# A change to a kernel

A Trainium2 kernel in raw Bass. Each change is traced through the code before it is run; then its result is given, and at the end why.

## The inputs

From the reference program:

~~~python
D_MODEL = 1024
BATCH = 1
SEQ = 512
DEPTH = 2
EXPAND = 2
D_MIX = EXPAND * D_MODEL
D_CONV = D_MIX // 2
D_RET = D_MIX - D_CONV
CONV_GROUPS = 8
CONV_K = 3
RET_HEADS = 8
RET_HEAD_DIM = D_RET // RET_HEADS
CHUNK = 128
ROPE_BASE = 10000.0
NORM_EPS = 1e-6
IN_COLS = 4 * D_CONV + 4 * D_RET
N_META = 16
EPS = 1e-6
SSD_D_INNER = 2 * D_MODEL
SSD_HEAD_DIM = 64
SSD_HEADS = SSD_D_INNER // SSD_HEAD_DIM
SSD_GROUPS = 8
SSD_HPG = SSD_HEADS // SSD_GROUPS
SSD_STATE = 128
SSD_CONV = 4
SSD_CHUNK = 128
SSD_CONV_DIM = SSD_D_INNER + 2 * SSD_GROUPS * SSD_STATE
SSD_IN_DIM = SSD_D_INNER + SSD_CONV_DIM + SSD_HEADS
MLA_HEADS = 16
MLA_NOPE = 64
MLA_ROPE = 32
MLA_V = 64
MLA_QK = MLA_NOPE + MLA_ROPE
MLA_Q_RANK = 384
MLA_KV_RANK = 256
MLA_IN_DIM = MLA_Q_RANK + MLA_KV_RANK + MLA_ROPE
ROPE_THETA = 10000.0
ATTN_BLOCK = 128
D_FF = 4 * D_MODEL
N_SSD_LAYERS = (DEPTH + 1) // 2
N_MLA_LAYERS = DEPTH // 2
_drawn_inputs = setup_inputs
def setup_inputs(seed=0):
    out = dict(first_inputs(seed))
    for name, value in second_inputs(seed + 1).items():
        if name != "x":
            out[name + "_2"] = value
    return out
def setup_inputs(seed=0):
    import zlib
    import numpy as np
    out = dict(_drawn_inputs(seed))
    spreads = {}
    factors = {'ln_mix_2': 3.541,
     'ln_mlp_2': 3.41,
     'ssd_conv_b_2': 3.505,
     'ssd_norm_2': 5.149,
     'mla_q_a_norm_2': 8.0,
     'mla_kv_a_norm_2': 8.0,
     'mla_q_norm_2': 8.0,
     'mla_k_norm_2': 8.0,
     'ssd_d_2': 4.262}
    for name, (base, spread) in spreads.items():
        noise = np.random.default_rng([zlib.crc32(name.encode()), seed]).standard_normal(out[name].shape)
        drawn = base * np.exp(spread * noise) if base else spread * noise
        out[name] = __import__('jax').numpy.asarray(drawn.astype(out[name].dtype))
    for name, factor in factors.items():
        out[name] = (out[name] * factor).astype(out[name].dtype)
    return out
~~~

## The kernel

This version passes the check below. Parts that the changes do not touch are left out, as marked.

~~~python
import numpy as np
import concourse.bass as bass
from concourse import mybir
from concourse.alu_op_type import AluOpType as ALU
F32 = mybir.dt.float32
F32R = mybir.dt.float32r
BF16 = mybir.dt.bfloat16
I32 = mybir.dt.int32
ACT = mybir.ActivationFunctionType
AX_X = mybir.AxisListType.X
AX_XY = mybir.AxisListType.XY
P = 128
# ... lines 13 to 29 left out
U_DT = LAYERS1 * LAYER1
U_SSD = U_DT + 1
U_SSD_OUT = U_SSD + GROUPS * GROUP
# ... lines 33 to 40 left out
LEAD = 3
# ... lines 42 to 70 left out
SIGNALS = (
# ... lines 72 to 81 left out
    "dt_scaled", "dt_a", "dt_v", "dt_turned", "dt_end", "lifted", "z_in", "z2",
# ... lines 83 to 91 left out
Q = 88
NC = L // Q
HG = 4
HC = 64 * HG
STATES = NC - 1
# ... lines 97 to 114 left out
class Memory:
    def __init__(self, nc, ins, out):
        self.nc, self.ins, self.out = nc, ins, out
        self.S = {name: nc.alloc_semaphore("s_" + name) for name in SIGNALS}
# ... lines 119 to 132 left out
        self.ident = self.sbuf("ident", [P, P])
# ... lines 134 to 150 left out
        self.psum = nc.alloc_psum_tensor("psum", [P, 8, 512], F32)
        self.scale = self.sbuf("scale", [P, L])
# ... lines 153 to 171 left out
        self.dte = self.sbuf("dte", [P, NC, 32], at=ssq_at + 2 * L)
        self.part = self.sbuf("part", [P, 2, L])
        self.cdec = self.sbuf("cdec", [P, 2, L - Q])
        self.flat_xdt = self.sbuf("flat_xdt", [P, NC * HC], at=self.top)
        self.xdt = self.sbuf("xdt", [P, NC, HC])
# ... lines 177 to 183 left out
        self.dt_tok, self.neg_a = self.sbuf("dt_tok", [P, NC, 32]), self.sbuf("neg_a", [P, NC, 32])
        self.fall = self.sbuf("fall", [P, NC, 32])
# ... lines 186 to 240 left out
def sync_program(g, e):
    S = g.S
    for u in range(UNITS):
# ... lines 244 to 246 left out
        if u == 1:
            for i in range(4):
                sync_x(g, e, i)
            for to, name in ((g.ident, "ident"), (g.ident16, "ident16"), (g.mask_t, "mask_t"),
# ... lines 251 to 257 left out
    S = g.S
# ... lines 259 to 263 left out
    S = g.S
# ... lines 265 to 270 left out
def pe_unit(g, e, u, bank, x, c0=0, width=(HALF, HALF), plan=None, m=P):
# ... lines 272 to 282 left out
    S = g.S
# ... lines 284 to 291 left out
    S = g.S
# ... lines 293 to 296 left out
        for u, bank in zip(units, banks):
# ... lines 298 to 304 left out
    S = g.S
# ... lines 306 to 314 left out
def pe_head(g, e, l, f):
    S = g.S
# ... lines 317 to 343 left out
    for j in range(SEQ // P):
        mm = e.transpose(g.psum[:, 7, P * j:P * j + P], g.v_t[:, P * j:P * j + P], g.ident[:, :])
# ... lines 346 to 349 left out
    e.wait_ge(S["k_rot"], t + 1)
    for j in range(SEQ // P):
        if j == 2:
            e.wait_ge(S["k_read"], t + 1)
            e.wait_ge(S["w_lo"], u + 6)
            pe_unit(g, e, u + 5, 1, x, META, (SEQ,)).then_inc(S["unit"], 1)
        if 4 * t + j >= 2:
            e.wait_ge(S["decayed"], 4 * t + j - 1)
        e.matmul(g.psum[:, 4 + j % 2, 0:WIDE1[j]], g.k[:, P * j:P * j + P], g.q[:, P * j:SEQ],
                 start=True, stop=True).then_inc(S["scores"], 1)
    e.wait_ge(S["w_lo"], u + 7)
    pe_unit(g, e, u + 6, 2, x, META, (SEQ,)).then_inc(S["unit"], 1)
    e.wait_ge(S["v"], t + 1)
    if t:
        e.wait_ge(S["ret_y"], t)
    for j in range(SEQ // P):
        e.wait_ge(S["decayed"], 4 * t + j + 1)
        mm = e.matmul(g.psum[:, 6, P * j:SEQ], g.v[:, j, :], g.s[:, OFF1[j]:OFF1[j] + WIDE1[j]],
                      start=j == 0, stop=j == 3)
    mm.then_inc(S["ret"], 1)
    e.wait_ge(S["c"], t + 1)
    e.wait_ge(S["w_lo"], u + 8)
    pe_unit(g, e, u + 7, 3, x, META, (SEQ,)).then_inc(S["unit"], 1)
    if t == 0:
        e.wait_ge(S["ones_r"], 1)
    e.wait_ge(S["ret_hi"], t + 1)
    e.matmul(g.psum[:, 7, :], g.ones_r[:, :], g.sq_parts[:, 0, 0:SEQ], start=True, stop=False)
    e.wait_ge(S["ret_lo"], t + 1)
    e.matmul(g.psum[:, 7, :], g.ones_r[:, :], g.sq_parts[:, 1, 0:SEQ], start=False,
             stop=True).then_inc(S["ret_total"], 1)
def pe_out1(g, e, l):
    S = g.S
    for m in range(KT):
        u = l * LAYER1 + HEADS1 * ITER1 + 2 * m
        x = (g.mix_hi, g.mix_lo)
        j = m % 2
        if l * KT + m >= 2:
            e.wait_ge(S["o_sq"], l * KT + m - 1)
        e.wait_ge(S["mix"], 16 * l + 15)
        e.wait_ge(S["w_lo"], u + 1)
        pe_unit(g, e, u, j, x, META, (SEQ,),
                [(n, n, j, n == 0, False) for n in range(8)]).then_inc(S["unit"], 1)
        e.wait_ge(S["w_lo"], u + 2)
        pe_unit(g, e, u + 1, j, x, META, (SEQ,), [(n, KT + n, j, False, False) for n in range(7)])
        e.wait_ge(S["mix"], 16 * l + 16)
        pe_unit(g, e, u + 1, j, x, META, (SEQ,),
                [(7, 2 * KT - 1, j, False, True)]).then_inc(S["unit"], 1)
def pe_post(g, e, l):
    S = g.S
    e.wait_ge(S["ossq"], (l + 1) * KT - 1)
    e.matmul(g.psum[:, 6, :], g.ones[:, :], g.ssq[:, 0:SEQ], start=True, stop=False)
    e.wait_ge(S["o_sq"], (l + 1) * KT)
    e.matmul(g.psum[:, 6, :], g.ones[:, :], g.square[:, 1, 0:SEQ], start=False,
             stop=True).then_inc(S["post_total"], 1)
def pe_dt(g, e):
    pe_units_behind_norm(g, e, 2, (U_DT, U_SSD), (4, 0), True)
def pe_dt_turn(g, e):
    S = g.S
    e.wait_ge(S["dt_v"], DT_ROWS)
    for j in range(NC):
        e.transpose(g.psum[0:Q, 6, 32 * j:32 * j + 32], g.square[0:32, 0, Q * j:Q * j + Q],
                    g.ident[0:32, 0:32])
    for j in range(NC):
        mm = e.transpose(g.psum[0:Q, 7, 32 * j:32 * j + 32], g.y2[0:32, 1, Q * j:Q * j + Q],
                         g.ident[0:32, 0:32])
    mm.then_inc(S["dt_turned"], 1)
# ... lines 416 to 422 stand in the diff
    u = U_SSD + GROUP * grp + i
    bank = (0, 2, 0, 2, 0, 0)[i]
    if blocks[0] == 0:
        if i == 0 and grp:
            e.wait_ge(S["z_in"], 2 * grp)
        if i == 1 and grp:
            e.wait_ge(S["state"], STEPS_OF_STATE * grp)
        if i == 1 and grp >= 2:
            e.wait_ge(S["mean"], rs_group(grp - 2))
        if 2 <= i < 5:
            e.wait_ge(S["lifted"], 4 * grp + i - 1)
        if i == 5:
            e.wait_ge(S["z_in"], 2 * grp + 1)
        e.wait_ge(S["w_lo"], u + 1)
    mm = pe_unit(g, e, u, bank, (g.h_hi, g.h_lo), plan=[(k, k, bank, k == 0, k == 7) for k in blocks])
    if blocks[-1] == KT - 1:
        mm.then_inc(S["unit"], 1)
def pe_ssd_b_turn(g, e, grp):
    S = g.S
# ... lines 442 to 450 stand in the diff
    mm.then_inc(S["b_turned"], 1)
def pe_ssd_cb(g, e, grp):
    S = g.S
    e.wait_ge(S["silu"], 4 * grp + 2)
    e.wait_ge(S["lifted"], 4 * grp + 4)
    for j in range(NC):
        at = slice(Q * j, Q * j + Q)
        mm = e.matmul(g.flat(2 * 512 + 248 + Q * j, Q)[0:Q], g.bt[:, at], g.ct[:, grp % 2, at],
                      start=True, stop=True)
    mm.then_inc(S["cb_sum"], 1)
def pe_ssd_x_turn(g, e, grp, c):
    S = g.S
    if c == 0:
        if grp:
            e.wait_ge(S["skip"], 2 * grp)
        else:
            e.wait_ge(S["dt_scaled"], 1)
        e.wait_ge(S["silu"], 4 * grp + 3)
    else:
        e.wait_ge(S["cb"], grp + 1)
        e.wait_ge(S["silu"], 4 * grp + 4)
    for j in range(NC):
        mm = e.transpose(g.flat((4, 2)[c] * 512 + 128 + P * j, P)[0:Q],
                         g.xs[:, 2 * grp + c, Q * j:Q * j + Q], g.ident[:, :])
    mm.then_inc(S["x_turned"], 1)
def pe_ssd_states(g, e, grp):
    S = g.S
    e.wait_ge(S["bt2"], grp + 1)
    e.wait_ge(S["xdt"], 4 * grp + 4)
    for j in range(STATES):
        mm = e.matmul(g.flat(2 * 512 + HC * j, HC), g.btt[0:Q, j, :], g.xdte[0:Q, j, :], start=True,
                      stop=True)
    mm.then_inc(S["states_sum"], 1)
def pe_ssd_a(g, e, grp, c):
    S = g.S
# ... lines 486 to 491 stand in the diff
        by, rows = g.sel[0:96, n + h:n + h + 1].to_broadcast([96, 64]), slice(64 * h, 64 * h + 64)
        e.matmul(g.flat(6 * 512 + 248 + Q, HALF - Q)[rows], by, g.rows[0:96, Q:HALF], start=True, stop=True)
        mm = e.matmul(g.flat(7 * 512, HALF)[rows], by, g.rows[0:96, HALF:L], start=True, stop=True)
    mm.then_inc(S["a_row"], 1)
def pe_ssd_state_y(g, e, grp, c):
    S = g.S
    if c == 0:
        e.wait_ge(S["state"], STEPS_OF_STATE * (grp + 1))
    else:
        e.wait_ge(S["skip"], 2 * grp + 1)
    for j in range(1, NC):
        mm = e.matmul(g.flat(4 * 512 + 248 + Q * j, Q), g.state[:, j - 1, P * c:P * c + P],
                      g.ct[:, grp % 2, Q * j:Q * j + Q], start=True, stop=True)
    mm.then_inc(S["c_state"], 1)
def pe_ssd_mask(g, e, grp, h):
    S = g.S
    n = HG * grp + h
    if h % 2 == 0:
        e.wait_ge(S["decay1"], n // 2 + 1)
    else:
        e.wait_ge(S["decay2"], n)
    for half in range(2):
        e.matmul(g.flat(6 * 512 + 248 + HALF * half, HALF)[0:Q], g.sel[0:96, n:n + 1].to_broadcast([96, Q]),
                 g.rows[0:96, HALF * half:HALF * half + HALF], start=True, stop=False)
        mm = e.matmul(g.flat(6 * 512 + 248 + HALF * half, HALF)[0:Q], g.ident16[0:Q, 0:Q],
                      g.mask_t[0:Q, 0:Q].unsqueeze(1).to_broadcast([Q, NC // 2, Q]), start=False,
                      stop=True)
    mm.then_inc(S["masked"], 1)
def pe_ssd_y(g, e, grp, h):
    S = g.S
    n, row = HG * grp + h, 64 * (h % 2)
    if h % 2 == 0:
        e.wait_ge(S["state_y"], 2 * grp + h // 2 + 1)
    e.wait_ge(S["weighted"], n + 1)
    for j in range(NC):
        mm = e.matmul(g.flat(4 * 512 + 248 + Q * j, Q)[row:row + 64], g.xdt[0:Q, j, 64 * h:64 * h + 64],
                      g.part[0:Q, h % 2, Q * j:Q * j + Q], start=True, stop=True)
    mm.then_inc(S["y_part"], 1)
def pe_ssd_total(g, e, grp, bank):
    S = g.S
    e.wait_ge(S["y_sq_hi"], grp + 1)
    e.wait_ge(S["y_sq_lo"], grp + 1)
    for half in range(2):
        for c in (1, 0):
            mm = e.matmul(g.psum[:, bank + half, 0:HALF], g.ones_r[:, :],
                          g.square_r[:, c, HALF * half:HALF * half + HALF], start=c == 1, stop=c == 0)
    mm.then_inc(S["group_total"], 1)
def pe_ssd_setup(g, e, grp):
    pe_ssd_unit(g, e, grp, 4, range(4))
    if grp == 0:
        pe_dt_end(g, e)
    pe_ssd_unit(g, e, grp, 4, range(4, 8))
    pe_ssd_b_turn(g, e, grp)
    pe_ssd_cb(g, e, grp)
    pe_ssd_unit(g, e, grp, 5, range(4))
    pe_ssd_x_turn(g, e, grp, 0)
    pe_ssd_x_turn(g, e, grp, 1)
    pe_ssd_unit(g, e, grp, 5, range(4, 8))
    pe_ssd_a(g, e, grp, 0)
    pe_ssd_states(g, e, grp)
    pe_ssd_mask(g, e, grp, 0)
OUT_UNITS = [(0, 0), (1, 0), (0, 1), (1, 1), (2, 0), (3, 0), (2, 1), (3, 1)]
OUT_UNITS += [(m, half) for m in range(4, KT) for half in range(2)]
OUT_BANKS = (0, 2, 4, 6, 0, 2, 4, 2)
def ssd_out_done(m):
    return U_SSD_OUT + OUT_UNITS.index((m, 1)) + 1
def pe_ssd_out(g, e, m, half, tiles=range(KT)):
    S = g.S
    u, bank = U_SSD_OUT + OUT_UNITS.index((m, half)), OUT_BANKS[m]
# ... lines 561 to 579 left out
    S = g.S
# ... lines 581 to 585 left out
    for grp in range(GROUPS):
# ... lines 587 to 634 left out
    S = g.S
# ... lines 636 to 642 left out
    S = g.S
# ... lines 644 to 668 left out
    S = g.S
# ... lines 670 to 702 left out
    S = g.S
# ... lines 704 to 710 left out
        bank = 4 + (5 * half + i) % 4
# ... lines 712 to 723 left out
    S = g.S
# ... lines 725 to 742 left out
    S = g.S
# ... lines 744 to 751 left out
    bank = 2 + half
# ... lines 753 to 761 left out
    S = g.S
# ... lines 763 to 779 left out
def pe_turn_p(g, e, i):
    S = g.S
# ... lines 782 to 788 left out
    for j in range(t + 1):
        e.transpose(g.psum[:, 6, P * j:P * j + P], p[:, META + P * j:META + P * j + P], g.ident[:, :])
    to = g.psum[:, 4, 0:P] if t == QT - 1 else g.psum[:, 6, P * (t + 1):P * (t + 2)]
    e.transpose(to, p[:, 0:P], g.ident[:, :]).then_inc(S["p_turned"], 1)
def pe_times_v(g, e, i):
    S = g.S
# ... lines 795 to 807 left out
def pe_out_turn(g, e, pair):
    S = g.S
# ... lines 810 to 814 left out
    for t in range(QT):
        mm = e.transpose(g.psum[:, 1, P * t:P * t + P], g.out2[:, pair % 2, t, :], g.ident[:, :])
# ... lines 817 to 824 left out
    S = g.S
    u, bank = U_MLA_OUT + m, MLA_BANKS[m]
# ... lines 827 to 898 left out
def act_split(g, e, u):
    S = g.S
    e.wait_ge(S[f"load{u % 2}"], 16 * (u // 2 + 1))
    if u >= 4:
        e.wait_ge(S["unit"], u - 3)
    e.activation(g.w_hi[:, u % 4, :], g.w_raw[:, u % 2, :], ACT.Copy).then_inc(S["w_hi"], 1)
def act_rsqrt(g, e, n, mean, rinv):
    S = g.S
# ... lines 907 to 909 left out
    e.activation(rinv, rinv, ACT.Exp, scale=-0.5).then_inc(S["rinv0"], 1)
def act_norm_tile(g, e, n, m):
    S = g.S
    c = columns(n)
    e.activation(g.h_hi[:, m, c], g.resid[:, m, c], ACT.Copy,
                 scale=g.gain(n, m)).then_inc(S["h_hi"], 1)
# ... lines 916 to 919 left out
        e.wait_ge(S["sq_sum"], n * (KT - 1) + m - 1)
    e.activation(g.square[:, m % 2, c], g.resid[:, m, c], ACT.Square).then_inc(S["sq"], 1)
def act_norm(g, e, n):
    c = columns(n)
    e.preload_act_table_set("natural_log_exp_and_others")
    act_rsqrt(g, e, RS_NORM[n], g.mean[:, c], g.scale[:, c])
def act_tables(g, e):
    S = g.S
    for n, t in enumerate((g.cos, g.sin)):
        e.wait_ge(S["angle"], n + 1)
        e.activation(t[:, :], t[:, :], ACT.Sin).then_inc(S["trig"], 1)
def act_head(g, e, l, f):
    S = g.S
    t = l * HEADS1 + f
    u = l * LAYER1 + f * ITER1
    T = slice(META, L)
    if t:
        e.wait_ge(S["decayed"], 4 * t)
    e.dma_start(g.decay[:, :], g.ins["decay"][f]).then_inc(S["decay"], 16)
    if f:
        act_split(g, e, u + LEAD)
    act_split(g, e, u + 1 + LEAD)
    act_split(g, e, u + 2 + LEAD)
    act_split(g, e, u + 3 + LEAD)
    e.wait_ge(S["v_turned"], t + 1)
    e.activation(g.v[:, :, :], g.psum[:, 7, :], ACT.Copy).then_inc(S["v"], 1)
    act_split(g, e, u + 4 + LEAD)
    act_split(g, e, u + 5 + LEAD)
    act_split(g, e, u + 6 + LEAD)
    e.wait_ge(S["cz_in"], t + 1)
    e.activation(g.cz[:, :], g.cz[:, :], ACT.Silu).then_inc(S["cz"], 1)
    e.wait_ge(S["conv_y"], t + 1)
    e.activation(g.mix_hi[:, f, T], g.y[:, 0, :], ACT.Copy).then_inc(S["mix_hi"], 1)
    act_split(g, e, u + 7 + LEAD)
    e.wait_ge(S["ret"], t + 1)
    e.activation(g.sq_parts[:, 0, 0:SEQ], g.psum[:, 6, :], ACT.Square).then_inc(S["ret_hi"], 1)
    e.activation(g.square[:, 0, 0:SEQ], g.psum[:, 6, :], ACT.Square).then_inc(S["ret_sq"], 1)
    e.wait_ge(S["rz_in"], t + 1)
    e.activation(g.rz[:, :], g.rz[:, :], ACT.Silu).then_inc(S["rz"], 1)
    act_rsqrt(g, e, rs_head(l, f), g.mean[:, 0:SEQ], g.rinv[:, 0:SEQ])
    e.wait_ge(S["mix_y"], t + 1)
    e.activation(g.mix_hi[:, KT + f, T], g.y[:, 1, :], ACT.Copy).then_inc(S["mix_hi"], 1)
def act_out1(g, e, l):
    S = g.S
    for m in range(KT):
        j = m % 2
        u = l * LAYER1 + HEADS1 * ITER1 + 2 * m
        act_split(g, e, u + LEAD)
        act_split(g, e, u + 1 + LEAD)
        e.wait_ge(S["unit"], u + 2)
        e.activation(g.o[:, m, :], g.psum[:, j, :], ACT.Copy,
                     scale=g.col("post", l * KT + m)).then_inc(S["o"], 1)
        if l * KT + m >= 2:
            e.wait_ge(S["ossq"], l * KT + m - 1)
        e.activation(g.square[:, j, 0:SEQ], g.psum[:, j, :], ACT.Square).then_inc(S["o_sq"], 1)
def act_post(g, e, l):
    S = g.S
    e.preload_act_table_set("natural_log_exp_and_others")
    act_rsqrt(g, e, rs_post(l), g.mean[:, 0:SEQ], g.rinv[:, 0:SEQ])
    if l == LAYERS1 - 1:
        e.wait_ge(S["meta"], 16)
    for m in range(KT):
        if m == 4:
            act_split(g, e, (l + 1) * LAYER1 + LEAD)
        e.wait_ge(S["resid"], l * KT + m + 1)
        act_norm_tile(g, e, l + 1, m)
# ... lines 986 to 992 stand in the diff
    e.activation(g.part[:, 1, :], g.part[:, 0, :], ACT.Exp).then_inc(S["dt_a"], 1)
    e.wait_ge(S["dt_v"], 5)
    e.activation(g.y2[:, 0, :], g.flat_xdt[:, 0:L], ACT.Ln).then_inc(S["dt_a"], 1)
# ... lines 996 to 1002 stand in the diff
    return (g.bt[:, :], g.ct[:, grp % 2, :], g.xs[:, 2 * grp, :], g.xs[:, 2 * grp + 1, :])[i]
def act_ssd_silus(g, e, grp):
    S = g.S
    if grp:
        for c in range(2):
            z = g.zs[:, 2 * (grp - 1) + c, :]
            e.wait_ge(S["z_in"], 2 * (grp - 1) + c + 1)
            e.activation(z, z, ACT.Silu).then_inc(S["z2"], 1)
    if grp < GROUPS:
        for i in range(4):
            t = ssd_channels(g, grp, i)
            e.wait_ge(S["conv2"], 4 * grp + i + 1)
            e.activation(t, t, ACT.Silu).then_inc(S["silu"], 1)
def act_ssd_squares(g, e, grp):
    S = g.S
    for c in range(2):
        e.wait_ge(S["gated"], 2 * grp + c + 1)
        e.activation(g.square[:, c, :], g.group_out(grp, c), ACT.Square).then_inc(S["y_sq"], 1)
def act_ssd_squares_high(g, e, grp):
    S = g.S
    e.wait_ge(S["y_sq_sum"], grp + 1)
    e.activation(g.square_r[:, 1, :], g.square[:, 0, :], ACT.Copy).then_inc(S["y_sq_hi"], 1)
def act_ssd_setup(g, e, grp):
    S = g.S
    act_split(g, e, U_SSD + GROUP * grp + 4 + LEAD)
    e.wait_ge(S["b_turned"], grp + 1)
    e.activation(g.btt[0:Q, :, :], g.flat(6 * 512 + 128, P * STATES)[0:Q], ACT.Copy).then_inc(S["bt2"], 1)
    act_split(g, e, U_SSD + GROUP * grp + 5 + LEAD)
    if grp:
        act_ssd_squares(g, e, grp - 1)
        act_ssd_squares_high(g, e, grp - 1)
def act_ssd_decays_from_start(g, e, grp, c):
    S = g.S
    e.wait_ge(S["a_row"], 2 * grp + c + 1)
    if grp:
        e.wait_ge(S["with_skip"], 2 * (grp - 1) + c + 1)
    e.activation(g.cdec[:, c, :], g.flat(6 * 512 + 248 + Q, L - Q), ACT.Exp).then_inc(S["decay1"], 1)
def act_ssd_decays(g, e, grp, h):
    S = g.S
    n = HG * grp + h
    at = 6 * 512 + 248
    if n == 0:
        e.wait_ge(S["dt_v"], DT_ALL)
    if n >= 2:
        e.wait_ge(S["y_part"], n - 1)
    if h == 0:
        act_ssd_decays_from_start(g, e, grp, 0)
    if h == 2 and grp:
        act_ssd_high(g, e, grp - 1)
    e.wait_ge(S["masked"], n + 1)
    for j in range(NC):
        a = e.activation(g.part[0:Q, h % 2, Q * j:Q * j + Q], g.flat(at + Q * j, Q)[0:Q], ACT.Exp,
                         bias=g.neg_a[0:Q, j, n:n + 1])
    a.then_inc(S["decay2"], 1)
def act_ssd_high(g, e, grp):
    S = g.S
    for c in range(2):
        e.wait_ge(S["group_y"], 2 * grp + c + 1)
        e.activation(g.mix_hi[:, 2 * grp + c, :], g.group_out(grp, c), ACT.Copy).then_inc(S["mix2_hi"], 1)
# ... lines 1062 to 1071 stand in the diff
        for h in range(HG):
            if h == 0:
                act_split(g, e, U_SSD + GROUP * (grp + 1) + LEAD)
            act_ssd_decays(g, e, grp, h)
            if h == 1:
                if grp:
                    act_rsqrt(g, e, rs_group(grp - 1), g.mean[:, 0:L], g.rinv[:, 0:L])
                act_ssd_decays_from_start(g, e, grp, 1)
            if h and (grp < GROUPS - 1 or h < HG - 1):
                act_split(g, e, U_SSD + GROUP * (grp + 1) + h + LEAD)
        act_ssd_silus(g, e, grp + 1)
        if grp < GROUPS - 1:
            act_ssd_setup(g, e, grp + 1)
    act_ssd_squares(g, e, GROUPS - 1)
    act_ssd_squares_high(g, e, GROUPS - 1)
    e.preload_act_table_set("natural_log_exp_and_others")
    act_rsqrt(g, e, rs_group(GROUPS - 1), g.mean[:, 0:L], g.rinv[:, 0:L])
    act_ssd_high(g, e, GROUPS - 1)
    for u in range(U_SSD_OUT + 6, U_SSD_OUT + 10):
        act_split(g, e, u)
    act_add(g, e, ADD_SSD, 0, 3)
    act_add(g, e, ADD_SSD, 1, 3)
    for m in range(2, KT):
        first = U_SSD_OUT + (8 + m if m < 4 else 2 * m + 4)
        for u in range(first, min(first + (1 if m < 4 else 2), U_MLP0 + LEAD)):
            act_split(g, e, u)
        act_add(g, e, ADD_SSD, m, 3)
def act_add(g, e, count, m, norm):
    if norm is not None:
        e.wait_ge(g.S["add"], count + m + 1)
        act_norm_tile(g, e, norm, m)
def act_mlp(g, e, which):
    S = g.S
    units, count, norm = ((U_MLP0, ADD_MLP0, 3), (U_MLP1, ADD_MLP1, 5))[which]
    c = columns(norm)
    act_norm(g, e, norm)
    for qi in range(QUARTERS):
        q = QUARTERS * which + qi
        for m in range(KT):
            n = q * KT + m + 1
            act_split(g, e, units + 2 * KT * qi + m + LEAD)
            e.wait_ge(S["relu"], n)
            if n > 2:
                e.wait_ge(S["hidden"], n - 2)
            e.activation(g.scaled[:, m % 2, c], g.square[:, m % 2, c],
                         ACT.Square).then_inc(S["relu_sq"], 1)
            e.activation(g.mix_hi[:, m, c], g.square[:, m % 2, c],
                         ACT.Square).then_inc(S["hidden_hi"], 1)
        for m in range(KT):
            u = units + 2 * KT * qi + KT + m
            if u + LEAD < UNITS:
                act_split(g, e, u + LEAD)
            act_add(g, e, count + qi * KT, m, 4 if which == 0 and qi == QUARTERS - 1 else None)
def act_latent(g, e):
    S = g.S
    e.dma_start(g.table[:, :], g.ins["rope_table"]).then_inc(S["table"], 16)
    act_norm(g, e, 4)
    for c in range(2):
        act_split(g, e, U_KV + c + LEAD)
        e.wait_ge(S["lat"], c + 1)
        e.activation(g.square[:, c, :], g.lat[:, c, :], ACT.Square).then_inc(S["lat_sq"], 1)
    act_split(g, e, U_KPE + LEAD)
    e.wait_ge(S["kpe_in"], 1)
    e.activation(g.ksq[64:96, :], g.p[64:96, 0, :], ACT.Square).then_inc(S["kpe_sq"], 1)
    act_rsqrt(g, e, rs_latent(0), g.mean[:, 0:L], g.rinv[:, 0:L])
    for c in range(2):
        e.wait_ge(S["lat_scaled"], c + 1)
        e.activation(g.mix_hi[:, 3 + c, :], g.scaled[:, c, :], ACT.Copy).then_inc(S["lat_hi"], 1)
    for c in range(3):
        act_split(g, e, U_Q + c + LEAD)
# ... lines 1142 to 1150 left out
def act_v(g, e, half):
    S = g.S
    act_split(g, e, U_V[half] + LEAD)
# ... lines 1154 to 1164 left out
    S = g.S
# ... lines 1166 to 1170 left out
def act_pair_keys(g, e, pair):
    S = g.S
# ... lines 1173 to 1180 left out
    for h in range(2):
        rows = slice(64 * h, 64 * h + 64)
        e.activation(halves(g.k2[0:64, pair % 2, h, :]), g.both(2)[rows], ACT.Copy,
                     scale=g.col("k_norm", 1, rows)).then_inc(S["k_raw"], 1)
def act_pair_rsqrt(g, e, pair, h):
    act_rsqrt(g, e, rs_qk(pair, h), g.norms(g.mean2, h), g.norms(g.rinv2[pair % 2], h))
def act_exp(g, e, i):
    S = g.S
# ... lines 1189 to 1194 left out
    e.activation(g.p[:, i % 2, 0:KEYS[t]], g.flat(at, KEYS[t]), ACT.Exp, bias=g.neg_top[:, n:n + 1],
                 scale=g.q_scale(pair, h, t),
                 accum_out=g.total[:, pair % 2, c:c + 1]).then_inc(S["exp2"], 1)
def act_copy_pt_meta(g, e, i):
    S = g.S
# ... lines 1200 to 1204 left out
    S = g.S
# ... lines 1206 to 1212 left out
    S = g.S
    e.wait_ge(S["out_turned"], pair + 1)
    e.activation(g.mix_hi[:, KT + pair, META:L], g.psum[:, 1, :], ACT.Copy).then_inc(S["mix3_hi"], 1)
def act_mla(g, e):
# ... lines 1217 to 1220 left out
    act_split(g, e, U_PAIRS[0] + LEAD)
    act_v(g, e, 1)
    act_split(g, e, U_PAIRS[1] + LEAD)
# ... lines 1224 to 1226 left out
    for i in range(ALL_STEPS):
# ... lines 1228 to 1238 left out
        elif n == 2:
            act_split(g, e, U_MLA_OUT + LEAD)
        if pair and n == 3:
            act_pair_out(g, e, pair - 1)
            if pair + 1 < PAIRS:
                act_split(g, e, U_PAIRS[pair + 1] + LEAD)
# ... lines 1245 to 1250 left out
def act_mla_out(g, e):
    for m in range(KT):
        if m:
            act_split(g, e, U_MLA_OUT + m + LEAD)
        act_add(g, e, ADD_MLA, m, 5)
def scalar_program(g, e):
    S = g.S
# ... lines 1258 to 1260 left out
    act_split(g, e, 0)
    act_split(g, e, 1)
    e.wait_ge(S["cols"], 16)
    for m in range(KT):
        if m == 2:
            act_split(g, e, 2)
        if m == 4:
            act_split(g, e, 3)
# ... lines 1269 to 1286 left out
def dve_mean(g, e, total, scale, mean):
    out = halves(mean) if len(total.shape) == 3 else mean
    e.tensor_scalar(out, total, scale, EPS, ALU.mult, ALU.add).then_inc(g.S["mean"], 1)
def dve_newton(g, e, n, mean, y):
    S = g.S
# ... lines 1292 to 1300 left out
    S = g.S
# ... lines 1302 to 1306 left out
def dve_norm(g, e, n):
    S = g.S
# ... lines 1309 to 1312 left out
    dve_newton(g, e, RS_NORM[n], g.mean[:, c], g.scale[:, c])
# ... lines 1314 to 1316 left out
def dve_scaled_tables(g, e, l):
    S = g.S
    r = g.scale[:, META:L]
# ... lines 1320 to 1322 left out
def dve_scale2(g, e, l):
    S = g.S
    r = g.scale[:, META:L]
# ... lines 1326 to 1328 left out
    S = g.S
# ... lines 1330 to 1336 left out
    S = g.S
# ... lines 1338 to 1346 left out
    S = g.S
# ... lines 1348 to 1362 left out
    S = g.S
# ... lines 1364 to 1370 left out
    S = g.S
# ... lines 1372 to 1383 left out
def dve_values(g, e, l, f):
    S = g.S
# ... lines 1386 to 1389 left out
    e.tensor_tensor(g.v_t[:, :], g.psum[:, 2, :], g.scale[:, META:L], ALU.mult).then_inc(S["v_t"], 1)
def dve_head(g, e, l, f):
    S = g.S
# ... lines 1393 to 1395 left out
    r = g.scale[:, T]
# ... lines 1397 to 1453 left out
    e.wait_ge(S["ret_total"], t + 1)
    dve_mean(g, e, g.psum[:, 7, :], 1.0 / P, g.mean[:, 0:SEQ])
    dve_newton(g, e, rs_head(l, f), g.mean[:, 0:SEQ], g.rinv[:, 0:SEQ])
    y = g.y[:, 1, :]
    e.tensor_tensor(y, g.psum[:, 6, :], g.rinv[:, 0:SEQ], ALU.mult).then_inc(S["ret_y"], 1)
    e.wait_ge(S["ret_y"], t + 1)
    e.wait_ge(S["rz"], t + 1)
    e.tensor_tensor(y, y, g.rz[:, :], ALU.mult).then_inc(S["mix_y"], 1)
    e.wait_ge(S["mix_hi"], 2 * t + 2)
    e.tensor_tensor(g.mix_lo[:, KT + f, T], y, g.mix_hi[:, KT + f, T].bitcast(F32),
                    ALU.subtract).then_inc(S["mix"], 1)
def dve_out1(g, e, l):
    S = g.S
    for m in range(KT - 1):
        e.wait_ge(S["o_sq"], l * KT + m + 1)
        e.wait_ge(S["ossq"], l * KT + m) if l * KT + m else None
        e.tensor_tensor(g.ssq[:, 0:SEQ], g.ssq[:, 0:SEQ], g.square[:, m % 2, 0:SEQ],
                        ALU.add).then_inc(S["ossq"], 1)
def dve_post(g, e, l):
    S = g.S
    T = slice(META, L)
    e.wait_ge(S["post_total"], l + 1)
    dve_mean(g, e, g.psum[:, 6, :], 1.0 / D, g.mean[:, 0:SEQ])
    dve_newton(g, e, rs_post(l), g.mean[:, 0:SEQ], g.rinv[:, 0:SEQ])
    if l == LAYERS1 - 1:
        e.wait_ge(S["meta"], 16)
    for m in range(KT):
        n = l * KT + m + 1
        if m >= 2:
            e.wait_ge(S["resid"], n - 2)
        e.wait_ge(S["o"], n)
        e.tensor_tensor(g.y[:, m % 2, :], g.o[:, m, :], g.rinv[:, 0:SEQ],
                        ALU.mult).then_inc(S["post_o"], 1)
        e.wait_ge(S["post_o"], n)
        e.tensor_tensor(g.resid[:, m, T], g.resid[:, m, T], g.y[:, m % 2, :],
                        ALU.add).then_inc(S["resid"], 1)
        if m:
            dve_norm_low(g, e, l + 1, m - 1)
    dve_norm_low(g, e, l + 1, KT - 1)
    e.memset(g.ssq[:, :], 0.0).then_inc(S["ossq"], 1)
    e.wait_ge(S["ossq"], (l + 1) * KT)
    dve_norm(g, e, l + 1)
DT_SUMS = 16 + NC
DT_ROWS = DT_SUMS + 6
DT_TOKENS = DT_ROWS + 2
DT_ALL = DT_TOKENS + 2
def dve_dt(g, e):
    S = g.S
    v, dt, ex = g.cbd[:, :], g.square[:, 0, :], g.part[:, 1, :]
    w, d = g.flat_xdt[:, 0:L], g.flat_xdt[:, L:2 * L]
    ln, eq = g.y2[:, 0, :], g.y2[:, 1, :]
    e.wait_ge(S["dt_scaled"], 1)
    e.memset(g.lift[:, :, 0:3], 0.0).then_inc(S["dt_v"], 1)
    e.tensor_scalar(v, v, g.col("dt_bias"), None, ALU.add).then_inc(S["dt_v"], 1)
    e.wait_ge(S["dt_v"], 2)
    e.tensor_scalar(dt, v, 0.0, None, ALU.max).then_inc(S["dt_v"], 1)
    e.wait_ge(S["dt_v"], 3)
    e.scalar_tensor_tensor(g.part[:, 0, :], dt, -2.0, v, ALU.mult, ALU.add).then_inc(S["dt_v"], 1)
    e.wait_ge(S["dt_a"], 2)
    e.tensor_scalar(w, ex, 1.0, None, ALU.add).then_inc(S["dt_v"], 1)
    e.wait_ge(S["dt_v"], 5)
    e.tensor_scalar(d, w, 1.0, None, ALU.subtract).then_inc(S["dt_v"], 1)
    e.wait_ge(S["dt_v"], 6)
    e.tensor_scalar(eq, d, 0.0, None, ALU.is_equal).then_inc(S["dt_v"], 1)
    e.wait_ge(S["dt_v"], 7)
# ... lines 1519 to 1524 stand in the diff
    e.wait_ge(S["dt_v"], 10)
    e.tensor_tensor(ln, ln, eq, ALU.add).then_inc(S["dt_v"], 1)
    e.wait_ge(S["dt_v"], 11)
    e.tensor_tensor(ln, ln, ex, ALU.mult).then_inc(S["dt_v"], 1)
    e.wait_ge(S["dt_v"], 12)
    e.tensor_tensor(dt, dt, ln, ALU.add).then_inc(S["dt_v"], 1)
def dve_dt_rows(g, e):
    S = g.S
    v, dt, rest, sums, rows = g.cbd[:, :], g.square[:, 0, :], g.part[:, 0, :], g.y2[:, 1, :], g.rows
    e.wait_ge(S["dt_a"], 1)
    e.wait_ge(S["dt_v"], 13)
    e.tensor_scalar(g.a[:, :], g.a[:, :], -1.0, None, ALU.mult).then_inc(S["dt_v"], 1)
    e.wait_ge(S["dt_v"], 14)
    e.tensor_scalar(v, dt, g.a[:, 0:1], None, ALU.mult).then_inc(S["dt_v"], 1)
    e.memset(g.part[:, 1, :], 1.0).then_inc(S["dt_v"], 1)
    e.wait_ge(S["dt_v"], 16)
    for j in range(NC):
        at = slice(Q * j, Q * j + Q)
        e.tensor_tensor_scan(sums[:, at], g.part[:, 1, 0:Q], v[:, at], 0.0, ALU.mult,
                             ALU.add).then_inc(S["dt_v"], 1)
    n = DT_SUMS
    e.wait_ge(S["dt_v"], n)
    e.tensor_copy(rows[:, :], sums).then_inc(S["dt_v"], 1)
    e.wait_ge(S["dt_v"], n + 1)
    e.tensor_tensor(rest, sums, rows[:, :], ALU.subtract).then_inc(S["dt_v"], 1)
    e.wait_ge(S["dt_v"], n + 2)
    e.tensor_copy(rows[32:64, :], rest[32:64, :]).then_inc(S["dt_v"], 1)
    e.tensor_copy(rows[64:96, :], rest[64:96, :]).then_inc(S["dt_v"], 1)
    e.wait_ge(S["dt_v"], n + 4)
    e.tensor_tensor(rest[64:96, :], rest[64:96, :], rows[64:96, :],
                    ALU.subtract).then_inc(S["dt_v"], 1)
    e.wait_ge(S["dt_v"], n + 5)
    e.tensor_copy(rows[64:96, :], rest[64:96, :]).then_inc(S["dt_v"], 1)
def dve_dt_tokens(g, e):
    S = g.S
    e.wait_ge(S["dt_turned"], 1)
    for out, bank, sign in ((g.dt_tok, 6, 1.0), (g.neg_a, 7, -1.0)):
        e.tensor_scalar(out[0:Q, :, :], g.psum[0:Q, bank, 0:32 * NC].rearrange("p (j h) -> p j h", h=32),
                        sign, None, ALU.mult).then_inc(S["dt_v"], 1)
def dve_dt_end(g, e):
    S = g.S
    e.wait_ge(S["dt_end"], 1)
# ... lines 1567 to 1573 stand in the diff
                    ALU.mult).then_inc(S["dt_v"], 1)
    e.wait_ge(S["dt_v"], DT_ALL)
def dve_ssd_lift(g, e, grp, i):
    S = g.S
    n = 4 * grp + i + 1
    e.wait_ge(S["unit"], U_SSD + GROUP * grp + i + 1)
    if n > 2:
        e.wait_ge(S["conv2"], n - 2)
    e.tensor_tensor(halves(g.lift[:, i % 2, 3:3 + L]), g.both((0, 2)[i % 2]), halves(g.scale[:, :]),
                    ALU.mult).then_inc(S["lifted"], 1)
def dve_ssd_gate(g, e, grp, c):
    S = g.S
    e.wait_ge(S["unit"], U_SSD + GROUP * grp + 4 + c + 1)
    e.tensor_tensor(halves(g.zs[:, 2 * grp + c, :]), g.both(0), halves(g.scale[:, :]),
                    ALU.mult).then_inc(S["z_in"], 1)
def dve_ssd_conv(g, e, grp, i, parts=range(4)):
    S = g.S
    ch = (16 + grp, 24 + grp, 2 * grp, 2 * grp + 1)[i]
    out, n = ssd_channels(g, grp, i), 4 * grp + i + 1
    for part in parts:
        if part == 0:
            if i == 0 and grp:
                e.wait_ge(S["cb_sum"], grp)
            if i == 1 and grp >= 2:
                e.wait_ge(S["c_state"], 2 * (grp - 1))
            e.wait_ge(S["dt_v"], 1)
            e.wait_ge(S["lifted"], n)
            e.tensor_scalar(out, g.lift[:, i % 2, 3:3 + L], g.col("ssd_conv", 4 * ch + 3),
                            g.col("ssd_bias", ch), ALU.mult, ALU.add).then_inc(S["tap2"], 1)
        else:
            e.wait_ge(S["tap2"], 3 * n - 3 + part)
            mm = e.scalar_tensor_tensor(out, g.lift[:, i % 2, 3 - part:3 - part + L],
                                        g.col("ssd_conv", 4 * ch + 3 - part), out, ALU.mult, ALU.add)
            mm.then_inc(S["tap2" if part < 3 else "conv2"], 1)
def dve_ssd_xdt(g, e, grp, c):
    S = g.S
    e.wait_ge(S["x_turned"], 2 * grp + c + 1)
    if grp == 0 and c == 0:
        e.wait_ge(S["dt_v"], DT_ALL)
    ps = g.flat((4, 2)[c] * 512 + 128, P * NC)[0:Q].rearrange("p (j h d) -> p j h d", j=NC, h=2)
    at, h0 = slice(P * c, P * c + P), HG * grp + 2 * c
    for out, by, n in ((g.xdt, g.dt_tok, NC), (g.xdte, g.dte, STATES)):
        e.tensor_tensor(out[0:Q, 0:n, at].rearrange("p j (h d) -> p j h d", h=2), ps[:, 0:n],
                        by[0:Q, 0:n, h0:h0 + 2].unsqueeze(3).to_broadcast([Q, n, 2, 64]),
                        ALU.mult).then_inc(S["xdt"], 1)
def dve_ssd_states(g, e, grp):
    S = g.S
    e.wait_ge(S["states_sum"], grp + 1)
    done = STEPS_OF_STATE * grp
    for j in range(STATES):
        ps, out = g.flat(2 * 512 + HC * j, HC), g.state[:, j, :]
        if j == 0:
            e.tensor_copy(out, ps).then_inc(S["state"], 1)
            continue
        fall = g.fall[:, j, HG * grp:HG * grp + HG].unsqueeze(2).to_broadcast([P, HG, 64])
        e.wait_ge(S["state"], done + 2 * j - 1)
        e.tensor_tensor(out.rearrange("p (h d) -> p h d", h=HG),
                        g.state[:, j - 1, :].rearrange("p (h d) -> p h d", h=HG), fall,
                        ALU.mult).then_inc(S["state"], 1)
        e.wait_ge(S["state"], done + 2 * j)
        e.tensor_tensor(out, out, ps, ALU.add).then_inc(S["state"], 1)
def dve_ssd_cb(g, e, grp):
    S = g.S
    e.wait_ge(S["cb_sum"], grp + 1)
    if grp == 0:
        e.wait_ge(S["dt_v"], DT_ALL)
# ... lines 1640 to 1643 left out
    S = g.S
# ... lines 1645 to 1650 left out
    S = g.S
# ... lines 1652 to 1660 left out
    e.scalar_tensor_tensor(g.group_out(grp, c)[:, Q:L], g.xs[:, 2 * grp + c, Q:L], g.col("ssd_d", 2 * grp + c),
                           cdec, ALU.mult, ALU.add).then_inc(S["with_skip"], 1)
def dve_ssd_skip(g, e, grp, c):
    S = g.S
    y, at = g.group_out(grp, c), 4 * 512 + 248
    e.wait_ge(S["y_part"], HG * grp + 2 * c + 2)
    e.wait_ge(S["with_skip"], 2 * grp + c + 1)
    e.scalar_tensor_tensor(y[:, 0:Q], g.xs[:, 2 * grp + c, 0:Q], g.col("ssd_d", 2 * grp + c), g.flat(at, Q),
                           ALU.mult, ALU.add).then_inc(S["first_skip"], 1)
    e.tensor_tensor(y[:, Q:L], y[:, Q:L], g.flat(at + Q, L - Q), ALU.add).then_inc(S["skip"], 1)
def dve_ssd_gated(g, e, grp, c):
    S = g.S
    n = 2 * grp + c + 1
    e.wait_ge(S["first_skip"], n)
    e.wait_ge(S["skip"], n)
    e.wait_ge(S["z2"], n)
    y = g.group_out(grp, c)
    e.tensor_tensor(y, y, g.zs[:, 2 * grp + c, :], ALU.mult).then_inc(S["gated"], 1)
def dve_ssd_squares_sum(g, e, grp):
    S = g.S
    e.wait_ge(S["y_sq"], 2 * grp + 2)
    e.tensor_tensor(g.square[:, 0, :], g.square[:, 0, :], g.square[:, 1, :], ALU.add).then_inc(S["y_sq_sum"], 1)
def dve_ssd_squares_low(g, e, grp):
    S = g.S
    e.wait_ge(S["y_sq_sum"], grp + 1)
    e.wait_ge(S["y_sq_hi"], grp + 1)
    e.tensor_tensor(g.square_r[:, 0, :], g.square[:, 0, :], g.square_r[:, 1, :].bitcast(F32),
                    ALU.subtract).then_inc(S["y_sq_lo"], 1)
def dve_ssd_mean(g, e, grp, bank):
    e.wait_ge(g.S["group_total"], grp + 1)
    dve_mean(g, e, g.both(bank), 1.0 / 256, g.mean[:, 0:L])
def dve_ssd_normed(g, e, grp):
    S = g.S
    dve_newton(g, e, rs_group(grp), g.mean[:, 0:L], g.rinv[:, 0:L])
    for c in range(2):
        y = g.group_out(grp, c)
        e.wait_ge(S["y_sq"], 2 * grp + c + 1)
        e.scalar_tensor_tensor(y, y, g.col("ssd_norm", 2 * grp + c), g.rinv[:, 0:L], ALU.mult,
                               ALU.mult).then_inc(S["group_y"], 1)
def dve_ssd_low(g, e, grp):
    S = g.S
    for c in range(2):
        e.wait_ge(S["mix2_hi"], 2 * grp + c + 1)
        e.tensor_tensor(g.mix_lo[:, 2 * grp + c, :], g.group_out(grp, c),
                        g.mix_hi[:, 2 * grp + c, :].bitcast(F32),
                        ALU.subtract).then_inc(S["mix2"], 1)
def dve_ssd_setup(g, e, grp):
    if grp:
        dve_ssd_gated(g, e, grp - 1, 0)
        dve_ssd_gated(g, e, grp - 1, 1)
    dve_ssd_gate(g, e, grp, 0)
    if grp == 0:
        dve_dt_end(g, e)
    dve_ssd_cb(g, e, grp)
    if grp:
        dve_ssd_squares_sum(g, e, grp - 1)
    dve_ssd_xdt(g, e, grp, 0)
    dve_ssd_xdt(g, e, grp, 1)
    dve_ssd_gate(g, e, grp, 1)
    if grp:
        dve_ssd_squares_low(g, e, grp - 1)
    dve_ssd_states(g, e, grp)
def dve_ssd(g, e):
    S = g.S
    e.wait_ge(S["unit"], U_DT + 1)
    e.tensor_tensor(halves(g.cbd[:, :]), g.both(4), halves(g.scale[:, :]),
# ... lines 1727 to 1740 stand in the diff
        last = grp == GROUPS - 1
        for h in range(HG):
            if h < 2:
                dve_ssd_weights(g, e, grp, h)
            if h == 0:
                dve_ssd_state_y(g, e, grp, 0)
            if grp and h == 1:
                dve_ssd_normed(g, e, grp - 1)
            if h == 1:
                dve_ssd_skip(g, e, grp, 0)
            if not last:
                dve_ssd_lift(g, e, grp + 1, h)
            if grp and h == 0:
                dve_ssd_mean(g, e, grp - 1, 2)
            if h == 1:
                if not last:
                    dve_ssd_conv(g, e, grp + 1, 1, range(0, 1))
                dve_ssd_weights(g, e, grp, 2)
                if not last:
                    dve_ssd_conv(g, e, grp + 1, 1, range(1, 2))
                dve_ssd_state_y(g, e, grp, 1)
            if h == 2 and last:
                dve_ssd_low(g, e, grp - 1)
            if h == 2:
                dve_ssd_weights(g, e, grp, 3)
            if h == 2 and grp and not last:
                dve_ssd_low(g, e, grp - 1)
            if not last:
                dve_ssd_conv(g, e, grp + 1, h, range(2 if h == 1 else 0, 4))
        dve_ssd_skip(g, e, grp, 1)
        if not last:
            dve_ssd_setup(g, e, grp + 1)
    grp = GROUPS - 1
    dve_ssd_gated(g, e, grp, 0)
    dve_ssd_gated(g, e, grp, 1)
    e.memset(g.ssq[:, :], 0.0).then_inc(S["ssq_zero"], 1)
    dve_ssd_squares_sum(g, e, grp)
    dve_ssd_squares_low(g, e, grp)
    dve_ssd_mean(g, e, grp, 6)
    dve_ssd_normed(g, e, grp)
    dve_ssd_low(g, e, grp)
def dve_norm_tile(g, e, norm, m):
    S = g.S
    c = columns(norm)
    dve_norm_low(g, e, norm, m)
    if m < KT - 1:
        done = (norm - 3) * KT + m
        e.wait_ge(S["sq"], norm * KT + m + 1)
        if done:
            e.wait_ge(S["ssq"], done)
        else:
            e.wait_ge(S["ssq_zero"], 1)
        e.tensor_tensor(g.ssq[:, c], g.ssq[:, c], g.square[:, m % 2, c], ALU.add).then_inc(S["ssq"], 1)
def dve_ssd_out(g, e):
    S = g.S
    for m in range(KT):
        e.wait_ge(S["unit"], ssd_out_done(m))
        r = halves(g.resid[:, m, :])
        e.tensor_tensor(r, r, g.both(OUT_BANKS[m]), ALU.add).then_inc(S["add"], 1)
        dve_norm_tile(g, e, 3, m)
def dve_mlp(g, e, which):
    S = g.S
    units, norm = ((U_MLP0, 3), (U_MLP1, 5))[which]
    c = columns(norm)
    def part(t):
        return t if which else halves(t)
# ... lines 1807 to 1809 left out
    for qi in range(QUARTERS):
        q = QUARTERS * which + qi
        for m in range(KT):
# ... lines 1813 to 1816 left out
            e.scalar_tensor_tensor(part(g.square[:, m % 2, c]), product(k), 0.0,
                                   part(g.scale[:, c]), ALU.max, ALU.mult).then_inc(S["relu"], 1)
# ... lines 1819 to 1831 left out
    S = g.S
# ... lines 1833 to 1840 left out
def dve_latent(g, e):
    S = g.S
# ... lines 1843 to 1854 left out
    for c in range(2):
        e.wait_ge(S["unit"], U_KV + c + 1)
        e.tensor_tensor(halves(g.lat[:, c, :]), g.both(2 * c), halves(g.scale[:, :]),
# ... lines 1858 to 1860 left out
    e.tensor_tensor(halves(kpe[64:128]), g.both(4)[64:128], halves(g.scale[64:128, :]),
# ... lines 1862 to 1876 left out
    for c in range(3):
        e.wait_ge(S["unit"], U_Q + c + 1)
        e.tensor_tensor(g.lat[:, 2 + c, 0:SEQ], g.psum[:, c, :], g.scale[:, META:L],
# ... lines 1880 to 1891 left out
    S = g.S
# ... lines 1893 to 1900 left out
def dve_pair_turn(g, e, pair, part):
    S = g.S
    a, s = slice(64, 96), slice(96, 128)
    out, other = g.q2[a, pair % 2, :, :], g.scaled[a, :, 0:SEQ]
    if part == 0:
        e.scalar_tensor_tensor(out, g.psum[a, 0:2, :], g.col("q_norm", rows=a),
                               g.table[a, META:L].unsqueeze(1).to_broadcast([32, 2, SEQ]), ALU.mult,
                               ALU.mult).then_inc(S["turn"], 1)
    elif part == 1:
        if pair:
            e.wait_ge(S["q2"], pair)
        e.scalar_tensor_tensor(other, g.psum[s, 0:2, :], g.col("q_norm", rows=s),
                               g.table[s, META:L].unsqueeze(1).to_broadcast([32, 2, SEQ]), ALU.mult,
# ... lines 1914 to 1918 left out
    S = g.S
# ... lines 1920 to 1926 left out
    S = g.S
# ... lines 1928 to 1939 left out
    S = g.S
# ... lines 1941 to 1952 left out
    S = g.S
# ... lines 1954 to 1962 left out
def dve_finish(g, e, pair, h):
    S = g.S
# ... lines 1965 to 1971 left out
    e.tensor_tensor(g.out2[:, pair % 2, :, 64 * h:64 * h + 64],
                    g.psum[:, 7, 256 * h:256 * h + 256].rearrange("p (t d) -> p t d", d=64),
                    share.unsqueeze(2).to_broadcast([P, QT, 64]), ALU.mult).then_inc(S["out2"], 1)
def dve_pair_out(g, e, pair):
    S = g.S
# ... lines 1977 to 2027 left out
    S = g.S
# ... lines 2029 to 2034 left out
    S = g.S
# ... lines 2036 to 2083 left out
def layout(x, positions, pre_norm, w_in, conv_w, w_out, post_norm, meta_tokens_2, ln_mix_2,
# ... lines 2085 to 2169 left out
    return {
# ... lines 2171 to 2178 left out
        "ident": np.eye(P, dtype=f32),
# ... lines 2180 to 2196 left out
~~~

## The check

Each version is built for the chip and then run in the instruction-level simulator with its race detector on. The run must end, and the outputs must be finite and agree with the reference within bounds. A version can fail by a data race, a semaphore race, a deadlock, NaN or inf, wrong values, a read of memory that it has not written, or a refusal by the build. The simulator fills memory that was never written with NaN and refuses most reads of bytes that still belong to an earlier tile.

## Change 1, to the kernel above

~~~diff
--- before.py
+++ after.py
@@ -416,7 +416,7 @@
 def pe_dt_end(g, e):
     S = g.S
     e.wait_ge(S["dt_v"], DT_TOKENS)
-    e.matmul(g.psum[:, 6, 0:32 * NC], g.ident[0:Q, Q - 1:Q].to_broadcast([Q, P]),
+    e.matmul(g.psum[:, 7, 256:256 + 32 * NC], g.ident[0:Q, Q - 1:Q].to_broadcast([Q, P]),
              g.neg_a[0:Q, :, :], start=True, stop=True).then_inc(S["dt_end"], 1)
 def pe_ssd_unit(g, e, grp, i, blocks=range(KT)):
     S = g.S
@@ -442,9 +442,6 @@
     e.wait_ge(S["silu"], 4 * grp + 1)
     if grp:
         e.wait_ge(S["decay2"], HG * grp)
-    else:
-        e.wait_ge(S["dt_v"], DT_ALL)
-        e.wait_ge(S["dt_a"], 4)
     for j in range(STATES):
         mm = e.transpose(g.flat(6 * 512 + 128 + P * j, P)[0:Q], g.bt[:, Q * j:Q * j + Q],
                          g.ident[:, :])
@@ -486,6 +483,9 @@
     n = HG * grp + 2 * c
     if c == 0:
         e.wait_ge(S["bt2"], grp + 1)
+        if grp == 0:
+            e.wait_ge(S["dt_v"], DT_ALL)
+            e.wait_ge(S["dt_a"], 4)
     else:
         e.wait_ge(S["decay2"], n)
     for h in range(2):
@@ -986,7 +986,6 @@
     act_norm(g, e, l + 1)
 def act_dt(g, e):
     S = g.S
-    act_split(g, e, U_SSD + LEAD)
     e.preload_act_table_set("natural_log_exp_and_others")
     e.activation(g.a[:, :], g.col("a_log"), ACT.Exp).then_inc(S["dt_a"], 1)
     e.wait_ge(S["dt_v"], 4)
@@ -996,7 +995,7 @@
 def act_dt_end(g, e):
     S = g.S
     e.wait_ge(S["dt_end"], 1)
-    e.activation(g.fall[:, :, :], g.psum[:, 6, 0:32 * NC], ACT.Exp, scale=-1.0).then_inc(S["dt_a"], 1)
+    e.activation(g.fall[:, :, :], g.psum[:, 7, 256:256 + 32 * NC], ACT.Exp, scale=-1.0).then_inc(S["dt_a"], 1)
     e.wait_ge(S["dt_v"], DT_TOKENS + 1)
     e.activation(g.dte[0:Q, :, :], g.dte[0:Q, :, :], ACT.Exp).then_inc(S["dt_a"], 1)
 def ssd_channels(g, grp, i):
@@ -1062,10 +1061,12 @@
 def act_ssd(g, e):
     S = g.S
     act_dt(g, e)
-    for i in range(1, 4):
-        act_split(g, e, U_SSD + i + LEAD)
+    act_split(g, e, U_SSD + LEAD)
+    act_split(g, e, U_SSD + 1 + LEAD)
     act_ssd_silus(g, e, 0)
+    act_split(g, e, U_SSD + 2 + LEAD)
     act_dt_end(g, e)
+    act_split(g, e, U_SSD + 3 + LEAD)
     act_ssd_setup(g, e, 0)
     for grp in range(GROUPS):
         e.preload_act_table_set("natural_log_exp_and_others")
@@ -1519,6 +1520,7 @@
     e.tensor_tensor(d, d, eq, ALU.add).then_inc(S["dt_v"], 1)
     e.wait_ge(S["dt_v"], 8)
     e.reciprocal(v, d).then_inc(S["dt_v"], 1)
+    dve_ssd_lift(g, e, 0, 1)
     e.wait_ge(S["dt_v"], 9)
     e.wait_ge(S["dt_a"], 3)
     e.tensor_tensor(ln, ln, v, ALU.mult).then_inc(S["dt_v"], 1)
@@ -1567,7 +1569,7 @@
     e.wait_ge(S["dt_a"], 4)
     e.wait_ge(S["dt_v"], DT_TOKENS)
     e.tensor_tensor(g.dte[0:Q, :, :], g.neg_a[0:Q, :, :],
-                    g.psum[0:Q, 6, 0:32 * NC].rearrange("p (j h) -> p j h", h=32),
+                    g.psum[0:Q, 7, 256:256 + 32 * NC].rearrange("p (j h) -> p j h", h=32),
                     ALU.subtract).then_inc(S["dt_v"], 1)
     e.wait_ge(S["dt_a"], 5)
     e.tensor_tensor(g.dte[0:Q, :, :], g.dte[0:Q, :, :], g.dt_tok[0:Q, :, :],
@@ -1727,14 +1729,13 @@
                     ALU.mult).then_inc(S["dt_scaled"], 1)
     dve_ssd_lift(g, e, 0, 0)
     dve_dt(g, e)
-    dve_ssd_lift(g, e, 0, 1)
     dve_ssd_conv(g, e, 0, 0)
     dve_ssd_lift(g, e, 0, 2)
     dve_dt_rows(g, e)
     dve_ssd_conv(g, e, 0, 1)
     dve_ssd_lift(g, e, 0, 3)
+    dve_dt_tokens(g, e)
     dve_ssd_conv(g, e, 0, 2)
-    dve_dt_tokens(g, e)
     dve_ssd_conv(g, e, 0, 3)
     dve_ssd_setup(g, e, 0)
     for grp in range(GROUPS):
~~~

### Trace

1. The hunks, in diff order.
   - `pe_dt_end`: output moves from bank 6 columns 0:192 to bank 7 columns 256:448.
   - `pe_ssd_b_turn`: for grp 0 the waits `dt_v >= DT_ALL` and `dt_a >= 4` go.
   - `pe_ssd_a`: the same two waits appear for grp 0, c 0.
   - `act_dt`: loses `act_split(U_SSD + LEAD)`.
   - `act_dt_end`: `g.fall` reads bank 7, 256:448.
   - `act_ssd`: splits U_SSD+3 and U_SSD+4 come after `act_dt`, U_SSD+5 after the silus, U_SSD+6 after `act_dt_end`.
   - `dve_dt`: gains `dve_ssd_lift(g, e, 0, 1)` after the reciprocal; `dve_ssd` loses it.
   - `dve_dt_end`: reads bank 7, 256:448.
   - `dve_ssd`: `dve_dt_tokens` moves ahead of conv 2.

2. Numbers. L = 16 + 512 = 528, Q = 88, NC = 6, STATES = 5, 32*NC = 192, HALF = 264. DT_SUMS = 22, DT_ROWS = 28, DT_TOKENS = 30, DT_ALL = 32. `dt_a` goes: 1 for `a`, 2 Exp, 3 Ln, 4 fall, 5 the dte Exp.

3. Does the moved dt_end output overwrite data still needed? `pe_dt_turn` puts neg_a's source in bank 7 columns 0:192, and `dve_dt_tokens` reads it. `pe_dt_end` waits `dt_v >= DT_TOKENS` (30), which both token reads have incremented. The output is 192 fp32 at 256, ending at 448, inside one bank. The group is one start/stop matmul. The WAR closes on that wait.

4. Is the ACT split order deadlock-free? The split sequence is still U_SSD+3, +4, +5, +6, +7. `act_split(u)` waits `unit >= u-3`. For U_SSD+3 that is U_SSD, the dt unit's predecessor. For U_SSD+5 it is U_SSD+2, units 0 and 1 of the group. Lift 1 on DVE needs unit i=1, whose weights U_SSD+1 precede the moved splits. `act_dt` waits only `dt_v` 4 and 5, both before the new lift position. Lift 3 needs unit 3, weights U_SSD+3, split right after `act_dt`, which nothing in lift 3's own chain blocks. No cycle appears in the printed lines.

5. Does the lift inside `dve_dt` disturb anything? It waits `unit >= U_SSD+2`, n = 2 so no conv2 wait, reads banks 2 and 3, writes `lift[:, 1, 3:531]` from `scale`. The zeroed columns 0:3 are untouched. It increments `lifted` second, after lift 0, as before. `dt_v` 10 comes after it, and DT_ROWS also came after lift 1 before the change, so PE's turn cannot form a new cycle with it. The address of `lift` against `flat_xdt` is in left-out lines.

6. Does moving `dve_dt_tokens` hang? It waits `dt_turned`, from PE after `dt_v >= 28`. The `dt_v` increments 1 to 28 all precede it on DVE. The PE caller is left out, but `pe_dt_turn` has no printed wait on conv 2 or 3. It increments `dt_v` 29 and 30, same values, same order among `dt_v` writers.

7. What does `pe_ssd_b_turn` write now? `g.flat(6 * 512 + 128 + P * j, P)` for j = 0..4: j = 0, 1, 2 cover bank 6 columns 128:512; j = 3 covers bank 7 columns 0:128; j = 4 covers bank 7 columns 128:256. The bytes end at 256, just where the dt_end result starts. Byte overlap is nil, which explains why the waits were dropped. The bank is the same, however: bank 7, partitions 0:88.

8. Is b_turn ordered against the readers of bank 7? The readers are ACT's `e.activation(g.fall[:, :, :], g.psum[:, 7, 256:256 + 32 * NC], ...)` and DVE's `e.tensor_tensor(g.dte[0:Q, :, :], g.neg_a..., g.psum[0:Q, 7, ...])`. In PE order: unit 4 blocks 0-3, `pe_dt_end`, unit 4 blocks 4-7, b_turn. For grp 0 b_turn waits only `silu >= 1`. ACT's first silu precedes `fall` on ACT, so that wait does not show `fall` done. Unit 4's waits (`lifted >= 3`, `w_lo >= U_SSD+5`) are met from ACT work before the silus. So b_turn need not follow either read.

9. Does the opposite order hold, the readers after b_turn? `fall` waits `dt_end >= 1`, which is set before unit 4's second half. Ahead of it on ACT are the four silus and split U_SSD+5, which need conv2 up to 4 and unit U_SSD+2, neither dependent on b_turn. DVE's dte read follows `dve_ssd_gate(0, 0)`, which waits for unit 4 complete, exactly when PE becomes free to start b_turn, and `dt_a >= 4`. Neither waits `b_turned`. PE's transposes and both reads are therefore unordered in both directions.

10. Is sharing a bank in disjoint columns a fault? The Trainium skill's PSUM page says a TensorE write and a ScalarE or VectorE read in one bank and 32-partition quadrant at once raise a collision, disjoint columns included, and that guarding goes by bank and quadrant, not address. Partitions 0:88 span quadrants 0 to 2; `fall` reads all four. The code itself follows this: `dve_dt_end` waits `dt_a >= 4` before its PSUM read although it consumes nothing of `fall`; that wait separates two engines' reads of one bank.

11. Remaining places. `pe_ssd_a` c 0 writes bank 7 columns 0:264, overlapping 256:264, and its moved waits (`DT_ALL`, `dt_a` 4) cover both readers. They are reachable: DVE's dt_end needs unit 4 and ACT's two steps, all issued earlier. ACT's `btt` copy, reading banks 6 and 7, follows the dte Exp, which waits `dt_v >= 31`, after DVE's PSUM read. `pe_ssd_cb` uses banks 2 and 3, and x_turn banks 4/5 and 2/3, clear of bank 7.

12. Weighing. Deadlock and stale-data suspicions close on named waits. What stands is b_turn's j = 3 and j = 4 writes to bank 7 against the ACT and DVE reads of its columns 256:448, with no semaphore either way. A check at byte level alone would let it through; a check that counts bank conflicts should report it. The forecast is a race by PSUM bank conflict in group 0's setup.

Verdict before the run: it fails with a data race (chance of passing: 32 in 100).

### Result

The version failed with a data race.

~~~text
PsumBankConflict: PSUM bank conflict (core 0): Activation READ(psum) and the earlier PE WRITE(psum) both use PSUM bank 7, partitions 0-31, and nothing orders them: the earlier instruction is PE instruction #4406 and engine Activation is only synchronized with PE instructions through #4377.
Prior Instruction I-13978 :  PE Matmult out=[dt.float32@psum_set+3712:[[4096, 88], [1, 128]]] in=[dt.float32@sb_ident_58_set:[[128, 128], [1, 128]], dt.float32@sb_bt_103_set+352:[[528, 128], [1, 88]]] start_tensor_calc=True stop_tensor_calc=True is_transpose=True tile_size=(128, 128) tile_position=(0, 0)  update:S[s_b_turned]++1
Current Instruction I-2676 : ACT Activation wait:S[s_dt_end]>=1 out=[dt.float32@sb_fall_110_set:[[192, 128], [1, 192]]] in=[dt.float32@psum_set+3840:[[4096, 128], [1, 192]], 0, -1, 0] func=ActivationFunctionType.Exp  update:S[s_dt_a]++1
~~~

## Trying a fix

Steps 8 to 10 found it. Offset 3712 belongs to PE's j = 4 transpose in `pe_ssd_b_turn`; 3840 is ACT's `g.fall` read, synchronized only through PE #4377, while the write is #4406. DVE's read shares the slip. Bank 5 separates both, guarded before `pe_ssd_x_turn`.

~~~diff
--- before.py
+++ after.py
@@ -417,5 +417,5 @@
     S = g.S
     e.wait_ge(S["dt_v"], DT_TOKENS)
-    e.matmul(g.psum[:, 7, 256:256 + 32 * NC], g.ident[0:Q, Q - 1:Q].to_broadcast([Q, P]),
+    e.matmul(g.psum[:, 5, 0:32 * NC], g.ident[0:Q, Q - 1:Q].to_broadcast([Q, P]),
              g.neg_a[0:Q, :, :], start=True, stop=True).then_inc(S["dt_end"], 1)
 def pe_ssd_unit(g, e, grp, i, blocks=range(KT)):
@@ -463,4 +463,6 @@
         else:
             e.wait_ge(S["dt_scaled"], 1)
+            e.wait_ge(S["dt_v"], DT_ALL)
+            e.wait_ge(S["dt_a"], 4)
         e.wait_ge(S["silu"], 4 * grp + 3)
     else:
@@ -484,7 +486,4 @@
     if c == 0:
         e.wait_ge(S["bt2"], grp + 1)
-        if grp == 0:
-            e.wait_ge(S["dt_v"], DT_ALL)
-            e.wait_ge(S["dt_a"], 4)
     else:
         e.wait_ge(S["decay2"], n)
@@ -996,5 +995,5 @@
     S = g.S
     e.wait_ge(S["dt_end"], 1)
-    e.activation(g.fall[:, :, :], g.psum[:, 7, 256:256 + 32 * NC], ACT.Exp, scale=-1.0).then_inc(S["dt_a"], 1)
+    e.activation(g.fall[:, :, :], g.psum[:, 5, 0:32 * NC], ACT.Exp, scale=-1.0).then_inc(S["dt_a"], 1)
     e.wait_ge(S["dt_v"], DT_TOKENS + 1)
     e.activation(g.dte[0:Q, :, :], g.dte[0:Q, :, :], ACT.Exp).then_inc(S["dt_a"], 1)
@@ -1570,5 +1569,5 @@
     e.wait_ge(S["dt_v"], DT_TOKENS)
     e.tensor_tensor(g.dte[0:Q, :, :], g.neg_a[0:Q, :, :],
-                    g.psum[0:Q, 7, 256:256 + 32 * NC].rearrange("p (j h) -> p j h", h=32),
+                    g.psum[0:Q, 5, 0:32 * NC].rearrange("p (j h) -> p j h", h=32),
                     ALU.subtract).then_inc(S["dt_v"], 1)
     e.wait_ge(S["dt_a"], 5)
~~~

Bank 5's old `dt_scaled` read precedes `dt_v` 30, which `pe_dt_end` awaits. Its next printed writer, `pe_ssd_x_turn` at c 0, now waits for both reads; those need unit 4 and earlier ACT work, not that turn, so no cycle appears. Moving the waits from `pe_ssd_a` is safe because it follows. The main risk is a hidden SBUF overlap, perhaps of `btt` with `dte` or `dt_tok`, now that `b_turned` no longer implies `DT_ALL`. Chance of passing: 83 in 100.

The patched version passed the check.

The pass confirms that bank 5 and the waits in `pe_ssd_x_turn` remove the reported conflict and that the feared SBUF overlap, a guess at left-out addresses, raised no fault; the version was not run on a chip. It cures the fault. `dt_v` 31 alone would order both reads, so `DT_ALL` also holds group 0's first x turn until the last `dte` multiply, and that overlap is given up.

## Why change 1 failed

The rule comes from the message, and the Trainium skill's PSUM page agrees: two engines in one bank and quadrant collide, disjoint columns included. In the passing kernel the two waits that the change moved to `pe_ssd_a` stood before the transposes and kept them behind both reads of bank 6. A chip would be harmed whenever the accesses coincide: the page reports an error status and wrong read data.

The trace in hindsight. Steps 7, 9 and 10 decided it, with the conclusion of step 8; the message confirms the missing order for ACT's `g.fall` read, the only pair that it names.

Step 4 is false in "U_SSD, the dt unit's predecessor": with U_SSD = U_DT + 1, `unit >= U_SSD` means that the dt unit itself is done. Step 8 is false in "are met from ACT work before the silus": `lifted` is incremented by DVE in `dve_ssd_lift`; ACT's printed part is the `w_hi` split, and the code that increments `w_lo` is left out.

Step 6 rests on the left-out caller of `pe_dt_turn`, and step 5 leaves the address of `lift` open. The result settles the doubt in step 12 whether disjoint columns count. The second unordered reader that step 9 named, DVE's `dte` subtraction, is no longer a hazard in the patched version: it reads bank 5, and the next printed writer there waits until `dt_v` is 32.

To carry over. When a PSUM result is moved to free columns and waits are dropped because the bytes no longer overlap, list every other engine's access to the same bank and 32-partition quadrants and find a wait ordering each pair.
